# Encoder layer: attention with gated unit, cross-attention, routed experts

A Trainium2 kernel in Tile, and a series of changes to it. Each change is traced through the code, then its result is given.

The kernel normalises and transposes four 128-row tiles, then runs rotary attention together with a spatial gating unit, then cross-attention over a memory, then two-choice routing over 16 experts. Most large matrix products split each operand into high and low `F32R` halves, and `mm3` adds three products of them in PSUM. The class `Weights` streams weight chunks through raw and converted slots, and the generator `fill` slips gating matmuls between attention units. ScalarE and VectorE empty PSUM, while GpSimd issues gathers, scatters and broadcast loads. `tc.manual_schedule()` keeps each engine's instructions in the code's order, and Tile adds the waits that tile accesses and tag slots require.

## The inputs

The reference program's inputs, by name, type and shape:

~~~text
x: float32 [1, 512, 1024]
mem: float32 [1, 256, 1024]
g_mix: float32 [1, 1024]
w_in: float32 [1, 1024, 3840]
g_q: float32 [1, 64]
g_k: float32 [1, 64]
w_att_out: float32 [1, 512, 1024]
sgu_ln_g: float32 [1, 512]
sgu_ln_b: float32 [1, 512]
w_s: float32 [1, 4, 128, 128]
b_s: float32 [1, 4, 128]
w_sgu_out: float32 [1, 512, 1024]
w_out: float32 [1, 1024, 1024]
g_cross: float32 [1, 1024]
g_mem: float32 [1, 1024]
w_cq: float32 [1, 1024, 512]
w_ckv: float32 [1, 1024, 1024]
w_co: float32 [1, 512, 1024]
g_moe: float32 [1, 1024]
w_rg: float32 [1, 1024, 4]
b_rg: float32 [1, 4]
w_re: float32 [1, 1024, 16]
b_re: float32 [1, 16]
w_gate: float32 [1, 16, 1024, 512]
w_up: float32 [1, 16, 1024, 512]
w_down: float32 [1, 16, 512, 1024]
g_final: float32 [1024]
~~~

## The kernel

This version passes the check below. Parts that the changes do not touch are left out, as marked.

~~~python
from contextlib import ExitStack
import concourse.bass as bass
import concourse.tile as tile
from concourse import mybir
from concourse._compat import with_exitstack
from concourse.masks import make_identity
F32 = mybir.dt.float32
F32R = mybir.dt.float32r
BF16 = mybir.dt.bfloat16
I32 = mybir.dt.int32
U32 = mybir.dt.uint32
AF = mybir.ActivationFunctionType
ALU = mybir.AluOpType
AX = mybir.AxisListType
PSUM = bass.MemoryType.PSUM
DRAM = bass.MemoryType.DRAM
P = 128
D = 1024
S = 512
NT = S // P
KT = D // P
EPS = 1e-6
NE = 16
NM = 256
BIGI = 65536.0
NCH = 6
POOLJ = 3
RSQ_MAGIC = float(0x5F3759DF - 2 ** 31)
FILL_RATE = 1.5
NTH = 6
NPP = 3
@with_exitstack
def encoder(ctx, tc, x, mem, wf, we, wr, br, gv, gcol, gqk, rope, lngb, wsT, bs, out):
    nc = tc.nc
    V, A, G, T = nc.vector, nc.scalar, nc.gpsimd, nc.tensor
    L, R = "left", "right"
    def pool(name, bufs=1, **kw):
        return tc.tile_pool(name=name, bufs=bufs, **kw)
    const = ctx.enter_context(pool("const", side=L))
    sm = ctx.enter_context(pool("small", bufs=3, side=L))
    wpool = ctx.enter_context(pool("w", side=L))
    ps_ = ctx.enter_context(pool("ps", bufs=2, space=PSUM))
    dr = ctx.enter_context(pool("dr", space=DRAM))
    manual = ExitStack()
    manual.enter_context(tc.manual_schedule())
    def bank(tag, name, shape=(P, 512), dt=F32):
        return ps_.tile(list(shape), dt, tag=tag, name=name)
    def bcast(dst, src, n, off=0):
        G.dma_start(dst, bass.AP(tensor=src.tensor, offset=src.offset + off, ap=[[0, P], [1, n]]))
    def halves(src, k):
        v = src.rearrange("p (k c) -> p k c", k=k // 2)
        return [v[:, i] for i in range(k // 2)]
    class Weights:
        def __init__(self):
            self.order, self.raw_free, self.hl_free = [], [], []
            self.raw, self.ready, self.slots = {}, {}, {}
            self.nd = self.ncv = 0
        def add_raw(self, pl, n, tag):
            self.raw_free += [(pl, f"{tag}{i}") for i in range(n)]
        def add_hl(self, pl, n, tag):
            self.hl_free += [(pl, f"{tag}{i}") for i in range(n)]
        def issue(self, n=99):
            while self.nd < len(self.order) and self.raw_free and n > 0:
                n -= 1
                pl, tag = self.raw_free.pop(0)
                src, name, k, onpool = self.order[self.nd]
                r = pl.tile([P, 2048], F32, tag=tag, name=f"r_{name}")
                nc.sync.dma_start(r, src)
                self.raw[self.nd] = (r, (pl, tag))
                self.nd += 1
        def pump(self, n=1):
            for _ in range(n):
                self.issue()
                c, i = divmod(self.ncv, 2)
                if c not in self.raw or not self.hl_free:
                    return
                src, name, k, onpool = self.order[c]
                r, slot = self.raw[c]
                pl, tag = self.hl_free.pop(0)
                h = pl.tile([P, 1024], F32R, tag="h" + tag, name=f"h{i}_{name}")
                l = pl.tile([P, 1024], F32R, tag="l" + tag, name=f"l{i}_{name}")
                rr = r[:, i * 1024:(i + 1) * 1024]
                A.activation(h, rr, AF.Copy)
                (G if onpool else V).tensor_tensor(l, rr, h, op=ALU.subtract)
                self.ready[c, i] = list(zip(halves(h, k), halves(l, k)))
                self.slots[c, i] = (pl, tag)
                if i:
                    del self.raw[c]
                    self.raw_free.append(slot)
                self.ncv += 1
            self.issue()
        def half(self, c, i):
            while (c, i) not in self.ready:
                n0 = self.ncv
                self.pump()
                assert self.ncv > n0, (c, i, self.order[c][1])
            return self.ready[c, i]
        def chunk(self, c):
            return self.half(c, 0) + self.half(c, 1)
        def done(self, c, i, n=1):
            self.hl_free.append(self.slots.pop((c, i)))
            del self.ready[c, i]
            self.pump(n)
        def done2(self, c, n=1):
            self.done(c, 0, n)
            self.done(c, 1, n)
    W = Weights()
# ... lines 108 to 117 left out
    def add_e(e, js):
        for j in js:
            cid[e, j] = len(W.order)
            W.order.append((we[e, j], f"e{e}_{j}", 4, j == POOLJ))
    for e in range(NE + 1):
        if e < NE:
            add_e(e, range(4))
        if e:
# ... lines 126 to 131 left out
    hTH = hpool.tile([P, KT, S], F32R, name="hTH")
    hTL = hpool.tile([P, KT, S], F32R, name="hTL")
    mg_s = ExitStack()
    mg = mg_s.enter_context(pool("mg", side=L))
    at_s = ExitStack()
    at = at_s.enter_context(pool("att", side=R))
    def ct(tag, shape, name, dt=F32):
        return at.tile(shape, dt, tag=tag, bufs={"c": 4, "d": 4, "pr": 3}[tag], name=name)
    xts = [ct("d", [P, D], f"xt{t}") for t in range(NT)]
    nc.sync.dma_start(xts[0], xv[:, 0, :])
    gmix = at.tile([P, D], F32, tag="uT", name="gmix")
    bcast(gmix, gv, D)
    for t in range(1, NT):
        if t < 3:
            W.issue(1)
        nc.sync.dma_start(xts[t], xv[:, t, :])
    W.issue()
    identf = const.tile([P, P], F32, name="identf")
    make_identity(nc, identf)
    identr = const.tile([P, P], F32R, name="identr")
    V.tensor_copy(identr, identf)
    def split(dst_h, dst_l, src):
        A.activation(dst_h, src, AF.Copy)
        V.tensor_tensor(dst_l, src, dst_h, op=ALU.subtract)
    def mm3(ps, terms, first=True, last=True):
        n = len(terms)
        for i, ((ah, al), (bh, bl)) in enumerate(terms):
            T.matmul(ps, ah, bh, start=first and i == 0, stop=False)
            T.matmul(ps, ah, bl, start=False, stop=False)
            T.matmul(ps, al, bh, start=False, stop=last and i == n - 1)
    def rsqrt_core(v0, n, name):
        v1 = sm.tile([P, n], F32, tag=f"rsv{n}", name=f"v1_{name}")
        y = sm.tile([P, n], F32, tag=f"rsy{n}", name=f"y_{name}")
        t = sm.tile([P, n], F32, tag=f"rst{n}", name=f"t_{name}")
        p = sm.tile([P, n], F32, tag=f"rsp{n}", name=f"p_{name}")
        def sq(v):
            if n == 1:
                V.tensor_scalar(t, y, y, v, op0=ALU.mult, op1=ALU.mult)
            else:
                V.tensor_tensor(t, y, y, op=ALU.mult)
                V.tensor_tensor(t, t, v, op=ALU.mult)
# ... lines 173 to 178 left out
        V.scalar_tensor_tensor(y, t, -3.0, y, op0=ALU.add, op1=ALU.mult)
        return y
    RS0 = 256.0 / 9.0
    def rsqrt(src, mul, add, n, name):
        v0 = sm.tile([P, n], F32, tag=f"rsu{n}", name=f"v0_{name}")
        V.tensor_scalar(v0, src, mul * RS0, add * RS0, op0=ALU.mult, op1=ALU.add)
        return rsqrt_core(v0, n, name)
    def rms_scale(src, junk, name):
        ss = sm.tile([P, 1], F32, tag="ss", name=f"ss_{name}")
        A.activation(junk, src, AF.Square, accum_out=ss)
        return rsqrt(ss, 1.0 / D, EPS, 1, name)
    def tr4(src, g, name):
        pt = bank("T", f"pt{g}_{name}", (P, 4, P))
        for k in range(4):
            T.transpose(pt[:, k, :], src[:, (g + k) * P:(g + k + 1) * P], identf)
        return pt
    def transposed(src, dh, dl, t, name):
        for g in range(0, KT, 4):
            pt = tr4(src, g, name)
            split(dh[:, g:g + 4, t * P:(t + 1) * P], dl[:, g:g + 4, t * P:(t + 1) * P], pt)
    tabs = at.tile([P, 2, NT, 64], F32, tag="th", bufs=NTH, name="tabs")
    G.dma_start(tabs, rope)
    gqks = at.tile([P, 4, 64], F32, tag="th", bufs=NTH, name="gqks")
    bcast(gqks.rearrange("p a c -> p (a c)"), gqk, 256)
    rtab = [at.tile([P, 2, NT, 64], F32, tag="th", bufs=NTH, name=f"rtab{i}") for i in range(2)]
    def rope_tables():
        for i in range(4):
            G.tensor_tensor(rtab[i // 2][:, i % 2], tabs[:, i % 2], gqks[:, i:i + 1, :].to_broadcast([P, NT, 64]), op=ALU.mult)
    qst = mg.tile([P, 8, S], F32R, tag="m1", name="qst")
    kst = mg.tile([P, 2, 3, S], F32R, tag="m2", name="kst")
    def rope_mul(src, nh, t, i0, name):
        cc, sn = rtab[i0 // 2][:, 0], rtab[i0 // 2][:, 1]
        if nh == 2:
            o, u = (at.tile([P, nh, 64], F32, tag=f"k{i}", name=f"r{i}_{name}") for i in range(2))
        else:
            o, u = ct("pr", [P, nh, 64], f"ro_{name}"), ct("pr", [P, nh, 64], f"ru_{name}")
        V.tensor_tensor(o, src, cc[:, t:t + 1, :].to_broadcast([P, nh, 64]), op=ALU.mult)
        V.tensor_tensor(u[:, :, 0:32], src[:, :, 32:64], sn[:, t:t + 1, 0:32].to_broadcast([P, nh, 32]), op=ALU.mult)
        V.tensor_tensor(u[:, :, 32:64], src[:, :, 0:32], sn[:, t:t + 1, 32:64].to_broadcast([P, nh, 32]), op=ALU.mult)
        return o, u
    def hsl(t, k):
        return hTH[:, k, t * P:(t + 1) * P], hTL[:, k, t * P:(t + 1) * P]
    def norm(t):
        jk = ct("c", [P, D], f"jk{t}")
        rs = rms_scale(xts[t], jk, f"x{t}")
        V.scalar_tensor_tensor(jk, xts[t], rs, gmix, op0=ALU.mult, op1=ALU.mult)
        return jk
    qp, kc, khl, qhl, qsc = {}, {}, {}, {}, {}
    def kv(t):
        w = W.chunk(cid["kv"])
        ps = bank("F", f"kv{t}")
        mm3(ps[:, :256], [(hsl(t, k), w[k]) for k in range(KT)])
        kc[t] = at.tile([P, P], F32, tag="pp", bufs=NPP, name=f"kc{t}")
        A.activation(kc[t], ps[:, 0:128], AF.Copy)
        split(kst[:, :, 2, t * P:t * P + 64], kst[:, :, 2, t * P + 64:(t + 1) * P],
              ps[:, 128:256].rearrange("p (g c) -> p g c", g=2))
    def q(t):
        w = W.chunk(cid["q0"]) + W.chunk(cid["q1"])
        qp[t] = bank("OS"[t // 2], f"q{t}")
        mm3(qp[t], [(hsl(t, k), w[k]) for k in range(KT)])
    def qkchain(t):
        k3 = kc[t].rearrange("p (h c) -> p h c", c=64)
        q3 = qp[t].rearrange("p (h c) -> p h c", c=64)
        jk = at.tile([P, 2, 64], F32, tag="hjk", name=f"hjk{t}")
        A.activation(jk, k3, AF.Square)
        jq = ct("c", [P, 8, 64], f"hjq{t}")
        A.activation(jq, q3, AF.Square)
        s = sm.tile([P, 10], F32, tag="hs", name=f"hs{t}")
        ko, ku = rope_mul(k3, 2, t, 2, f"k{t}")
        qo, qu = rope_mul(q3, 8, t, 0, f"q{t}")
        V.tensor_reduce(s[:, 8:10], jk, axis=AX.X, op=ALU.add)
        V.tensor_reduce(s[:, 0:8], jq, axis=AX.X, op=ALU.add)
        G.tensor_tensor(qo, qo, qu, op=ALU.add)
        v0 = sm.tile([P, 10], F32, tag="rsu10", name=f"v0_h{t}")
        V.tensor_scalar(v0[:, 0:8], s[:, 0:8], RS0, 64.0 * EPS * RS0, op0=ALU.mult, op1=ALU.add)
        V.tensor_scalar(v0[:, 8:10], s[:, 8:10], RS0 / 64.0, EPS * RS0, op0=ALU.mult, op1=ALU.add)
        V.tensor_tensor(ko, ko, ku, op=ALU.add)
        r = rsqrt_core(v0, 10, f"h{t}")
        qsc[t] = const.tile([P, 8], F32, name=f"qsc{t}")
        V.tensor_copy(qsc[t], r[:, 0:8])
        V.tensor_tensor(ko, ko, r[:, 8:10, None].to_broadcast([P, 2, 64]), op=ALU.mult)
        kb = at.tile([P, 2, 2, 2, 64], F32R, tag="th", bufs=NTH, name=f"kb{t}")
        kh, kl = kb[:, 0], kb[:, 1]
        krb = ko[:, :, None, :].to_broadcast([P, 2, 2, 64])
        V.tensor_copy(kh, krb)
        V.tensor_tensor(kl, krb, kh, op=ALU.subtract)
        khl[t] = (kh, kl)
        o = ct("d", [P, 8, 2, 64], f"qhl{t}", F32R)
        split(o[:, :, 0], o[:, :, 1], qo)
        qhl[t] = o
    def ktr(t):
        pk = bank("T", f"pk{t}", (P, 4, P), F32R)
        for g in range(2):
            for a in range(2):
                T.transpose(pk[:, 2 * a + g, :], khl[t][a][:, g].rearrange("p a c -> p (a c)"), identr)
        A.activation(kst[:, :, 0:2, t * P:(t + 1) * P], pk.rearrange("p (a g) c -> p g a c", a=2), AF.Copy)
    def qtr(t):
        for g in range(0, 8, 4):
            pq = bank("T", f"pq{t}_{g}", (P, 4, P), F32R)
            for h in range(4):
                T.transpose(pq[:, h, :], qhl[t][:, g + h].rearrange("p a c -> p (a c)"), identr)
            A.activation(qst[:, g:g + 4, t * P:(t + 1) * P], pq, AF.Copy)
# ... lines 281 to 288 left out
        if t + 1 < NT:
            transposed(jks[t + 1], hTH, hTL, t + 1, f"x{t + 1}")
        if t == NT - 1:
            W.done2(cid["kv"])
        q(t)
        if t + 2 < NT:
            jks[t + 2] = norm(t + 2)
        if t:
            qkchain(t - 1)
    W.done2(cid["q0"])
    W.done2(cid["q1"])
    uT = at.tile([P, 4, S], F32, tag="uT", name="uT")
    vgs = {}
    lnt = {}
    def ln_consts():
        lnt["lg"] = ct("d", [P, 2, S], "lg")
        bcast(lnt["lg"].rearrange("p a c -> p (a c)"), lngb, 2 * S)
        lnt["bw"] = ct("d", [P, 2, 4, P], "bw")
        bcast(lnt["bw"][:, 0].rearrange("p a c -> p (a c)"), bs, 512)
        G.dma_start(lnt["bw"][:, 1], wsT)
    C_G = 0.7978845608028654 * 0.044715
    def gelu2(dst, ps, name):
        w = ct("pr", [P, dst.shape[-1]], f"gl_{name}")
        A.activation(w, ps, AF.Square)
        V.scalar_tensor_tensor(w, w, 1.0 / 0.044715, ps, op0=ALU.add, op1=ALU.mult)
        A.activation(w, w, AF.Tanh, scale=C_G)
        V.scalar_tensor_tensor(dst, w, 1.0, ps, op0=ALU.add, op1=ALU.mult)
    def su_units():
        for c in range(2):
            ch = cid[f"su{c}"]
            for cc in range(2):
                ps = bank("F", f"su{c}_{cc}")
                for i in range(4):
                    w = W.half(ch, i // 2)
                    mm3(ps, [((w[(2 * i + k) % 4][0][:, cc * P:(cc + 1) * P], w[(2 * i + k) % 4][1][:, cc * P:(cc + 1) * P]),
                              (hTH[:, 2 * i + k], hTL[:, 2 * i + k])) for k in range(2)], first=i == 0, last=i == 3)
                    if cc and i % 2:
                        W.done(ch, i // 2, 2)
                    if i == 3:
                        gelu2(uT[:, 2 * c + cc], ps, f"u{c}{cc}")
                    yield
    def sv_units():
        ln_consts()
        for j in range(2):
            vgs[j] = ct("d", [P, 2, S], f"vg{j}")
        for c in range(2):
            ch = cid[f"sv{c}"]
            for t in range(NT):
                ps = bank("F", f"sv{c}_{t}")
                for i in range(2):
# ... lines 339 to 344 left out
                    yield
                    if c and i:
                        ln(t)
    def ln(t):
        vg = vgs[t // 2][:, t % 2]
        st = sm.tile([P, 6], F32, tag="bst", name=f"bst{t}")
        V.bn_stats(st, vg)
        mv = sm.tile([P, 2], F32, tag="bmv", name=f"bmv{t}")
        V.bn_aggr(mv, st)
        rs = rsqrt(mv[:, 1:2], 1.0, 4.0 * EPS, 1, f"ln{t}")
        V.tensor_scalar(vg, vg, mv[:, 0:1], rs, op0=ALU.subtract, op1=ALU.mult)
        G.tensor_tensor(vg, vg, lnt["lg"][:, 0], op=ALU.mult)
        G.tensor_tensor(vg, vg, lnt["lg"][:, 1], op=ALU.add)
    def vm(t):
        vg = vgs[t // 2][:, t % 2]
        pm = bank("F", f"vm{t}")
        for g in range(4):
            T.matmul(pm[:, g * P:(g + 1) * P], vg[:, g * P:(g + 1) * P], lnt["bw"][:, 1, g], start=True, stop=True)
        tm = ct("pr", [P, 4, P], f"tm{t}")
        V.tensor_tensor(tm, pm.rearrange("p (g c) -> p g c", g=4), lnt["bw"][:, 0], op=ALU.add)
        us = uT[:, :, t * P:(t + 1) * P]
        V.scalar_tensor_tensor(us, tm, 0.5, us, op0=ALU.mult, op1=ALU.mult)
    oT = at.tile([P, 4, S], F32, name="oT")
    sst, ptt = {}, {}
    def s_unit(u):
# ... lines 370 to 374 left out
        mx = sm.tile([P, 1], F32, tag="mx", name=f"mx{u}")
        V.tensor_reduce(mx, ps, axis=AX.X, op=ALU.max)
        nm = sm.tile([P, 1], F32, tag="nm", name=f"nm{u}")
        V.tensor_scalar(nm, mx, qsc[t][:, h:h + 1], -1.0, op0=ALU.mult, op1=ALU.mult)
        sx = sm.tile([P, 1], F32, tag="sx", name=f"sx{u}")
        pr = at.tile([P, S], F32, tag="pp", bufs=NPP, name=f"p{u}")
        A.activation(pr, ps, AF.Exp, bias=nm, scale=qsc[t][:, h:h + 1], accum_out=sx)
        sst[u] = (pr, sx)
    def n_unit(u):
        pr, sx = sst[u]
        rx = sm.tile([P, 1], F32, tag="rx", name=f"rx{u}")
        V.reciprocal(rx, sx)
        V.tensor_scalar(pr, pr, rx, None, op0=ALU.mult)
    def t_unit(u):
        j, tt = divmod(u, 2)
        if tt == 0:
            ptt[j] = (ct("c", [P, 4, 256], f"pth{j}", F32R), ct("c", [P, 4, 256], f"ptl{j}", F32R))
        pt = tr4(sst[u][0], 0, f"p{u}")
        s_ = slice(tt * P, (tt + 1) * P)
        split(ptt[j][0][:, :, s_], ptt[j][1][:, :, s_], pt)
    def pv_unit(j):
        h, hf = divmod(j, 2)
        po = bank("O", f"po{j}")
        for kt in range(4):
            vv = kst[:, h // 4, 2, kt * P:(kt + 1) * P]
            T.matmul(po[:, :256], vv, ptt[j][0][:, kt], start=kt == 0, stop=False)
            T.matmul(po[:, :256], vv, ptt[j][1][:, kt], start=False, stop=kt == 3)
        ou = at.tile([64, 256], F32, tag="ou", bufs=1, name=f"ou{j}")
        A.activation(ou, po[64:128, :256], AF.Copy)
        r0 = (h % 2) * 64
        V.tensor_tensor(oT[r0:r0 + 64, h // 2, hf * 256:(hf + 1) * 256], po[0:64, :256], ou, op=ALU.add)
    gates = {}
    hS = [(hTH[:, k], hTL[:, k]) for k in range(KT)]
    def gate_units(cts):
        for ct_ in cts:
            ch = cid[f"{'ab'[ct_ % 2]}{ct_ // 2}"]
            for gi in range(2):
                w = W.half(ch, gi)
                ps = bank("F", f"g{gi}_{ct_}")
                for i in range(4):
                    mm3(ps, [(w[2 * i + k], hS[2 * i + k]) for k in range(2)], first=i == 0, last=i == 3)
                    if i == 3:
                        W.done(ch, gi)
                        th = at.tile([P, S], F32, tag="th", bufs=NTH, name=f"th{gi}_{ct_}")
# ... lines 419 to 421 left out
    def chain(*gs):
        for g in gs:
            yield from g
    NU = 8 * NT
    fill = chain(su_units(), sv_units(), gate_units(range(3)))
    nf = 0
    def run_fill(target):
        nonlocal nf
        while nf < target:
            nf += 1
            next(fill, None)
    run_fill(2)
    qkchain(NT - 1)
    for t in range(NT):
        run_fill(3 + t)
        ktr(t)
        qtr(t)
    vms = list(range(NT))
    nf0 = nf
    for sl in range(NU + 5):
        if 1 <= sl <= NU:
            n_unit(sl - 1)
        if sl < NU:
            s_unit(sl)
        run_fill(nf0 + int((sl + 1) * FILL_RATE))
        if vms and nf >= 36 + 2 * vms[0]:
            vm(vms.pop(0))
        if 2 <= sl < NU + 2:
            t_unit(sl - 2)
        if sl >= 4 and sl % 2 == 0 and (sl - 4) // 2 < NU // 2:
            pv_unit((sl - 4) // 2)
    for t in vms:
# ... lines 454 to 456 left out
    def pairsplit(tag, src, i, name):
        h_ = ct(tag, [P, 2, S], f"{name}h{i}", F32R)
        l_ = ct(tag, [P, 2, S], f"{name}l{i}", F32R)
        split(h_, l_, src[:, 2 * i:2 * i + 2])
        return [(h_[:, k], l_[:, k]) for k in range(2)]
    mgH = mg.tile([P, KT, S], F32R, tag="m1", name="mgH")
    mgL = mg.tile([P, KT, S], F32R, tag="m2", name="mgL")
# ... lines 464 to 478 left out
    def yp(cp):
        for j in range(2):
            yproj(cp, j, 0, oS)
            yproj(cp, j, 1, sS)
    sS = pairsplit("d", uT, 0, "sS") + pairsplit("d", uT, 1, "sS")
    oS = pairsplit("c", oT, 0, "oS") + pairsplit("c", oT, 1, "oS")
    yp(0)
# ... lines 486 to 492 left out
    xr = xp.tile([P, NT, D], F32, name="xr")
# ... lines 494 to 497 left out
    gmem = cr.tile([P, D], F32, tag="gain", name="gmem")
    bcast(gmem, gv, D, 2 * D)
    mT = cr.tile([P, 2, KT, NM], F32R, tag="D", name="mT")
    mj = []
    for t in range(2):
        mt = cr.tile([P, D], F32, tag="P2", bufs=2, name=f"mt{t}")
# ... lines 504 to 506 left out
    def memnorm(t):
        if t == 0:
            mjn["t"] = cr.tile([P, 2, D], F32, tag="q2", bufs=1, name="mjn")
        jk = mjn["t"][:, t]
        rs = rms_scale(mj[t], jk, f"m{t}")
        V.scalar_tensor_tensor(jk, mj[t], rs, gmem, op0=ALU.mult, op1=ALU.mult)
        mjn[t] = jk
    h2H = cr.tile([P, KT, S], F32R, tag="E", bufs=2, name="h2H")
    h2L = cr.tile([P, KT, S], F32R, tag="E", bufs=2, name="h2L")
    mS = [[(mgH[:, k, t * P:(t + 1) * P], mgL[:, k, t * P:(t + 1) * P]) for k in range(KT)] for t in range(NT)]
    gx = {}
    for n in range(2):
        pso = [bank("SO"[t // 2], f"wo{n}_{t}") for t in range(NT)]
        for c in range(2):
# ... lines 521 to 534 left out
            elif c == 0:
                for t in range(2):
                    transposed(mjn[t], mT[:, 0], mT[:, 1], t, f"m{t}")
                gx["c"] = cr.tile([P, D], F32, tag="gain", name="gcross")
                bcast(gx["c"], gv, D, D)
    def h2(t):
        jk = cr.tile([P, D], F32, tag="P2", bufs=2, name=f"xj{t}")
        rs = rms_scale(xr[:, t, :], jk, f"c{t}")
        V.scalar_tensor_tensor(jk, xr[:, t, :], rs, gx["c"], op0=ALU.mult, op1=ALU.mult)
        return jk
# ... lines 545 to 549 left out
    k2 = kv2.tile([P, 2, 4, NM], F32R, name="k2")
    v2 = kv2.tile([P, 2, 2, S], F32R, name="v2")
    def k2u(c, cc):
        ch = cid[f"k2{c}"]
        w = W.chunk(ch)
        ps = bank("F", f"k2{c}_{cc}")
        cs = slice(cc * P, (cc + 1) * P)
        mm3(ps[:, :NM], [((w[k][0][:, cs], w[k][1][:, cs]), (mT[:, 0, k], mT[:, 1, k])) for k in range(KT)])
        if cc:
            W.done2(ch)
        split(k2[:, 0, 2 * c + cc], k2[:, 1, 2 * c + cc], ps[:, :NM])
# ... lines 561 to 583 left out
    q2 = cr.tile([P, 2, 4, S], F32R, tag="q2", name="q2")
    sc2 = 128.0 ** -0.5
    def q2u(c, hf):
        sl = slice(hf * 256, (hf + 1) * 256)
        w = W.chunk(cid[f"cq{c}"])
        for cc in range(2):
            ps = bank("SO"[cc], f"q2{hf}_{c}{cc}")
            cs = slice(cc * P, (cc + 1) * P)
            mm3(ps[:, :256], [((w[k][0][:, cs], w[k][1][:, cs]), (h2H[:, k, sl], h2L[:, k, sl])) for k in range(KT)])
            split(q2[:, 0, 2 * c + cc, sl], q2[:, 1, 2 * c + cc, sl], ps[:, :256])
        if hf:
            W.done2(cid[f"cq{c}"])
    s2t, pt2 = {}, {}
    def s2u(t, hp):
# ... lines 598 to 603 left out
        mx = sm.tile([P, 2], F32, tag="mx2", name=f"mx2{nm_}")
        V.tensor_reduce(mx, ps, axis=AX.X, op=ALU.max)
        V.tensor_scalar(mx, mx, -sc2, None, op0=ALU.mult)
        if hp == 0:
            s2t[t] = cr.tile([P, 4, NM], F32, tag="P2", bufs=2, name=f"p2{t}")
        p2 = s2t[t][:, 2 * hp:2 * hp + 2]
        sx = sm.tile([P, 2], F32, tag="sx2", name=f"sx2{nm_}")
# ... lines 611 to 615 left out
    def t2u(t, hp):
        hf, tt = divmod(t, 2)
        if tt == 0 and hp == 0:
            pt2[hf] = cr.tile([P, 2, 8, 256], F32R, tag="E", bufs=2, name=f"pt2{hf}")
        pb = bank("T", f"p2T{t}_{hp}", (P, 4, P))
        for j in range(2):
            for m in range(2):
                T.transpose(pb[:, 2 * j + m, :], s2t[t][:, 2 * hp + j, m * P:(m + 1) * P], identf)
        g4 = slice(4 * hp, 4 * hp + 4)
        s_ = slice(tt * P, (tt + 1) * P)
        split(pt2[hf][:, 0, g4, s_], pt2[hf][:, 1, g4, s_], pb)
    o2 = {}
    def pv2u(hf):
        if not o2:
            o2["t"] = cr.tile([P, 2, 4, S], F32R, tag="D", name="o2")
        sl = slice(hf * 256, (hf + 1) * 256)
        for h in range(4):
            ps = bank("O", f"o2{hf}_{h}")
            mm3(ps[:, :256], [((v2[:, 0, m, h * P:(h + 1) * P], v2[:, 1, m, h * P:(h + 1) * P]),
                               (pt2[hf][:, 0, 2 * h + m], pt2[hf][:, 1, 2 * h + m])) for m in range(2)])
            split(o2["t"][:, 0, h, sl], o2["t"][:, 1, h, sl], ps[:, :256])
    rtr = ctx.enter_context(pool("rtr", side=L))
    def rt_(shape, name, dt=F32):
        return rtr.tile(shape, dt, name=name)
# ... lines 640 to 645 left out
    gmoe = cr.tile([P, D], F32, tag="gain", name="gmoe")
    bcast(gmoe, gv, D, 3 * D)
    io16 = rt_([P, NE], "io16")
    G.iota(io16, pattern=[[1, NE]], base=-99, channel_multiplier=0, allow_small_or_imprecise_dtypes=True)
    io128 = rt_([P, P], "io128", BF16)
    G.iota(io128, pattern=[[1, P]], base=0, channel_multiplier=0, allow_small_or_imprecise_dtypes=True)
# ... lines 652 to 657 left out
    G.memset(ones, 1.0)
    vals = rt_([P, NT, NE, 4], "vals", BF16)
    G.tensor_copy(vals[:, :, :, 0], pid[:, :, None].to_broadcast([P, NT, NE]))
    for t in range(NT):
        G.memset(vals[:, t, :, 1], float(t * P))
    G.memset(vals[:, :, :, 2], 1.0)
    lgt = rt_([P, NT, 20], "lgt")
    h3d = dr.tile([S, D], F32, name="h3d")
    ybuf = dr.tile([2 * S, D], F32, name="ybuf")
# ... lines 667 to 686 left out
    def wco(t):
        if t == 0:
            h3T["t"] = cr.tile([P, 2, KT, P], F32, tag="q2", name="h3T")
# ... lines 690 to 697 left out
        jk = cr.tile([P, D], F32, tag="P2", bufs=2, name=f"h3{t}")
        h3r[t] = (rms_scale(xr[:, t, :], jk, f"h3{t}"), jk)
    def rlog(t):
        rs, jk = h3r[t]
        for g in range(0, KT, 4):
            pt = tr4(xr[:, t, :], g, f"h3{t}")
            A.activation(h3T["t"][:, t % 2, g:g + 4], pt, AF.Copy)
        pl = bank("F", f"lg{t}")
        for k in range(KT):
            T.matmul(pl[:, :P], h3T["t"][:, t % 2, k], wrs[:, k], start=k == 0, stop=k == KT - 1)
        V.scalar_tensor_tensor(lgt[:, t, :], pl[:, :20], rs, brs, op0=ALU.mult, op1=ALU.add)
        V.scalar_tensor_tensor(jk, xr[:, t, :], rs, gmoe, op0=ALU.mult, op1=ALU.mult)
        G.dma_start(h3d[t * P:(t + 1) * P, :], jk)
    wco(0)
    t2u(2, 0)
# ... lines 713 to 723 left out
    def bc16(ap):
        return ap[:, :, None].to_broadcast([P, NT, NE])
    iob = io16[:, None, :].to_broadcast([P, NT, NE])
    ig = io16[:, None, 0:4].to_broadcast([P, NT, 4])
    glog, elog = lgt[:, :, 0:4], lgt[:, :, 4:20]
# ... lines 729 to 739 left out
    msk = msk.rearrange("p t g e -> p t (g e)")
    em = rt_([P, NT, NE], "em")
    V.tensor_tensor(em, elog, msk, op=ALU.mult)
    V.tensor_scalar(msk, msk, 1.0e38, -1.0e38, op0=ALU.mult, op1=ALU.add)
    V.tensor_tensor(em, em, msk, op=ALU.add)
    def top(src, name):
        m = rt_([P, NT], f"m{name}")
        V.tensor_reduce(m, src, axis=AX.X, op=ALU.max)
        c = rt_([P, NT, NE], f"c{name}")
        V.tensor_tensor(c, src, bc16(m), op=ALU.is_ge)
        V.tensor_tensor(c, c, iob, op=ALU.mult)
        i = rt_([P, NT], f"i{name}")
        V.tensor_reduce(i, c, axis=AX.X, op=ALU.min)
        V.tensor_tensor(c, iob, bc16(i), op=ALU.is_equal)
        return m, i, c
    m1, i1, oh1 = top(em, "1")
    V.scalar_tensor_tensor(em, oh1, -3.0e38, em, op0=ALU.mult, op1=ALU.add)
    m2, i2, oh2 = top(em, "2")
    M = rt_([P, NT, NE], "M", BF16)
    V.tensor_tensor(M, oh1, oh2, op=ALU.add)
    pp = bank("O", "pos")
    cnt = bank("S", "cnt")
    for t in range(NT):
        for t2 in range(t + 1):
            T.matmul(pp[:, t * NE:(t + 1) * NE], tri if t2 == t else ones, M[:, t2], start=t2 == 0, stop=t2 == t)
    for t in range(NT):
        T.matmul(cnt[:, :NE], ones, M[:, t], start=t == 0, stop=t == NT - 1)
    ihi = rt_([P, NT], "ihi")
    V.tensor_tensor(ihi, i1, i2, op=ALU.max)
    hi = rt_([P, NT, NE], "hi")
    V.tensor_tensor(hi, iob, bc16(ihi), op=ALU.is_equal)
    V.tensor_scalar(vals[:, :, :, 3], hi, 512.0, None, op0=ALU.mult)
    posm = rt_([P, NT, NE], "posm")
    V.scalar_tensor_tensor(posm, pp[:, :NT * NE].rearrange("p (t e) -> p t e", t=NT), 1.0, M, op0=ALU.add, op1=ALU.mult)
    V.tensor_scalar(posm, posm, -1.0, None, op0=ALU.add)
    cr_s_close = [kvs, cr_s]
    for s_ in cr_s_close:
        s_.close()
    mo = ctx.enter_context(pool("moe", bufs=2, side=R))
    raw3 = ctx.enter_context(pool("raw3", side=R))
    W.add_raw(raw3, 6, "ry")
    NXE = 2
    xes = []
    for i in range(NXE):
        t = mo.tile([P, D], F32, bufs=1, name=f"xe{i}")
        G.memset(t, 0.0)
        xes.append(t)
    scat = []
    def ids(name, pos_t, val_t, xe):
        oh = mo.tile([P, NT, P], BF16, tag="oh", name=f"oh_{name}")
        for t in range(NT):
            V.tensor_scalar(oh[:, t], io128, pos_t(t), None, op0=ALU.is_equal)
        pi = bank("T", f"ids_{name}")
        for t in range(NT):
            T.matmul(pi[:, :4], oh[:, t], val_t(t), start=t == 0, stop=t == NT - 1)
        c4 = sm.tile([P, 4], F32, tag="c4", name=f"c4_{name}")
        V.tensor_copy(c4, pi[:, :4])
        f = sm.tile([P, 3], F32, tag="f3", name=f"f3_{name}")
        V.tensor_scalar(f[:, 0:1], c4[:, 2:3], -BIGI, BIGI, op0=ALU.mult, op1=ALU.add)
        V.scalar_tensor_tensor(f[:, 1:2], c4[:, 0:1], c4[:, 1:2], f[:, 0:1], op0=ALU.add, op1=ALU.add)
        V.tensor_tensor(f[:, 2:3], f[:, 1:2], c4[:, 3:4], op=ALU.add)
        ix = sm.tile([P, 2], I32, tag="ix", bufs=5, name=f"ix_{name}")
        V.tensor_copy(ix, f[:, 1:3])
        G.indirect_dma_start(out=xe, out_offset=None, in_=h3d,
                             in_offset=bass.IndirectOffsetOnAxis(ap=ix[:, 0:1], axis=0),
                             bounds_check=S - 1, oob_is_err=False)
        return ix
    def xtr(name, xe):
        xh = mo.tile([P, KT, P], F32R, tag="xh", name=f"xh_{name}")
        xl = mo.tile([P, KT, P], F32R, tag="xl", name=f"xl_{name}")
        transposed(xe, xh, xl, 0, f"xt_{name}")
        return xh, xl
    def htr(name, g):
        hh = mo.tile([P, 4, P], F32R, tag="hh", bufs=1, name=f"hh_{name}")
        hl = mo.tile([P, 4, P], F32R, tag="hl", bufs=1, name=f"hl_{name}")
        split(hh, hl, tr4(g, 0, f"h_{name}"))
        return hh, hl
    def proj(ps, st, k0, w, first, last):
        mm3(ps, [((st[0][:, k0 + k], st[1][:, k0 + k]), w[k]) for k in range(len(w))], first=first, last=last)
    def scatter(name, y, ix):
        return G.indirect_dma_start(out=ybuf, out_offset=bass.IndirectOffsetOnAxis(ap=ix[:, 1:2], axis=0),
                                    in_=y, in_offset=None, bounds_check=2 * S - 1, oob_is_err=False)
    ixs, xT, gs, hT = {}, {}, {}, {}
    def ids_e(e):
        ixs[e] = ids(f"e{e}", lambda t: posm[:, t, e:e + 1], lambda t: vals[:, t, e, :], xes[e % NXE])
    ids_e(0)
    xT[0] = xtr("e0", xes[0])
    W.pump(4)
    ids_e(1)
    d = rt_([P, NT], "d")
    eg = rt_([P, NT, 4], "eg")
    gval = rt_([P, NT], "gval")
    wlo = rt_([P, NT], "wlo")
    whi = rt_([P, NT], "whi")
    def combine_weights():
        V.tensor_tensor(eg, glog, gmb, op=ALU.subtract)
# ... lines 836 to 859 left out
    posd = dr.tile([NE, P, NT], F32, name="posd")
    vald = dr.tile([NE, P, NT * 4], BF16, name="vald")
    cmax = rt_([P, 1], "cmax")
    def overflow_tables():
        V.tensor_reduce(cmax, cnt[:, :NE], axis=AX.X, op=ALU.max)
        V.tensor_copy(cmaxi, cmax)
        pse = rt_([P, NE, NT], "pse")
        G.tensor_copy(pse, posm.rearrange("p t e -> p e t"))
        vse = rt_([P, NE, NT, 4], "vse", BF16)
        G.tensor_copy(vse, vals.rearrange("p t e c -> p e t c"))
        G.dma_start(posd.rearrange("e p t -> p e t"), pse)
        G.dma_start(vald.rearrange("e p c -> p e c"), vse.rearrange("p e t c -> p e (t c)"))
    ybanks = {}
    def expert_period(e):
        if e < NE:
            gp, up = bank("S", f"g_e{e}"), bank("O", f"u_e{e}")
            for j in range(4):
                c = cid[e, j]
                for i in range(2):
                    w = W.half(c, i)
                    proj(gp if j < 2 else up, xT[e], 4 * (j % 2) + 2 * i, w, j % 2 == 0 and i == 0, j % 2 == 1 and i == 1)
                    W.done(c, i)
                    if j == 0 and i == 1 and e:
                        hT[e - 1] = htr(f"e{e - 1}", gs[e - 1])
                    if j == 2 and i == 0:
                        g = mo.tile([P, 512], F32, tag="g", name=f"g_{e}")
                        A.activation(g, gp, AF.Silu)
                        gs[e] = g
            V.tensor_tensor(gs[e], gs[e], up, op=ALU.mult)
        else:
            hT[e - 1] = htr(f"e{e - 1}", gs[e - 1])
        if e + 1 < NE:
            xT[e + 1] = xtr(f"e{e + 1}", xes[(e + 1) % NXE])
        if e + 2 < NE:
            ids_e(e + 2)
        if e:
            y = mo.tile([P, D], F32, tag="y", name=f"y_e{e - 1}")
            for n in range(2):
                c = cid[e - 1, 4 + n]
                ps = bank("F", f"y{n}_e{e - 1}")
                for i in range(2):
                    w = W.half(c, i)
                    proj(ps, hT[e - 1], 2 * i, w, i == 0, i == 1)
                    W.done(c, i)
                A.activation(y[:, n * 512:(n + 1) * 512], ps, AF.Copy)
            s_ = scatter(f"e{e - 1}", y, ixs[e - 1])
            for o in scat:
                tc.declare_no_dep(s_.ins, o.ins, reason="distinct rows")
            scat.append(s_)
    for e in range(NE + 1):
        expert_period(e)
        if e == 0:
# ... lines 912 to 914 left out
    nover = nc.values_load(cmaxi[0:1, 0:1], min_val=0, max_val=S)
    for b in range(1, NT):
        with tc.If(nover > b * P):
            with tc.For_i(0, NE, 1) as ev:
                pe = sm.tile([P, NT], F32, tag="pe", name=f"pe{b}")
                nc.sync.dma_start(pe, posd[bass.ds(ev, 1)].rearrange("a p t -> (a p) t"))
                ve = sm.tile([P, NT, 4], BF16, tag="ve", name=f"ve{b}")
                nc.sync.dma_start(ve.rearrange("p t c -> p (t c)"), vald[bass.ds(ev, 1)].rearrange("a p t -> (a p) t"))
                V.tensor_scalar(pe, pe, -float(b * P), None, op0=ALU.add)
                ix = ids(f"o{b}", lambda t: pe[:, t:t + 1], lambda t: ve[:, t, :], xes[0])
                st = xtr(f"o{b}", xes[0])
                def oc(j):
                    r = wpool.tile([P, 2048], F32, tag=f"rw{j % 2}", name=f"r_o{b}_{j}")
                    nc.sync.dma_start(r, we[bass.ds(ev, 1), j].rearrange("a p c -> (a p) c"))
                    res = []
                    for i in range(2):
                        n_ = (2 * j + i) % 6
                        h = wpool.tile([P, 1024], F32R, tag=f"hb{n_}", name=f"h{i}_o{b}_{j}")
                        l = wpool.tile([P, 1024], F32R, tag=f"lb{n_}", name=f"l{i}_o{b}_{j}")
                        split(h, l, r[:, i * 1024:(i + 1) * 1024])
                        res += list(zip(halves(h, 4), halves(l, 4)))
                    return res
                gp, up = bank("S", f"g_o{b}"), bank("O", f"u_o{b}")
                for j in range(4):
                    proj(gp if j < 2 else up, st, 4 * (j % 2), oc(j), j % 2 == 0, j % 2 == 1)
                g = mo.tile([P, 512], F32, tag="g", name=f"g_o{b}")
                A.activation(g, gp, AF.Silu)
                V.tensor_tensor(g, g, up, op=ALU.mult)
                ht = htr(f"o{b}", g)
                y = mo.tile([P, D], F32, tag="y", name=f"y_o{b}")
                for n in range(2):
                    ps = bank("F", f"y{n}_o{b}")
                    proj(ps, ht, 0, oc(4 + n), True, True)
                    A.activation(y[:, n * 512:(n + 1) * 512], ps, AF.Copy)
                scatter(f"o{b}", y, ix)
    gfin = mo.tile([P, D], F32, tag="gf", bufs=1, name="gfin")
    bcast(gfin, gv, D, 4 * D)
    ov = out.rearrange("(t p) d -> p t d", p=P)
    for t in range(NT):
        for s_, w in ((0, wlo), (1, whi)):
            yt = mo.tile([P, D], F32, tag="xh" if s_ else "xl", name=f"yt{t}_{s_}")
            nc.sync.dma_start(yt, ybuf[s_ * S + t * P:s_ * S + (t + 1) * P, :])
            V.scalar_tensor_tensor(xr[:, t, :], yt, w[:, t:t + 1], xr[:, t, :], op0=ALU.mult, op1=ALU.add)
        jk = mo.tile([P, D], F32, tag="y", name=f"fj{t}")
        rs = rms_scale(xr[:, t, :], jk, f"fin{t}")
        V.scalar_tensor_tensor(jk, xr[:, t, :], rs, gfin, op0=ALU.mult, op1=ALU.mult)
        nc.sync.dma_start(ov[:, t, :], jk)
def layouts(i):
    import numpy as np
# ... lines 964 to 967 left out
    def cols(w):
        kt, n = w.shape[0] // P, w.shape[1]
        return w.reshape(kt, P, n).transpose(1, 0, 2)
    def flat(w):
        return cols(w).reshape(P, -1)
    wq = w_in[:, :512].reshape(D, 8, 64)[:, :, perm].reshape(D, 512)
    wk = w_in[:, 512:640].reshape(D, 2, 64)[:, :, perm].reshape(D, 128)
# ... lines 975 to 994 left out
    gt, up, dn = f["w_gate"][0], f["w_up"][0], f["w_down"][0]
    we = np.empty((NE, NCH, P, 2048), gt.dtype)
    for e in range(NE):
        for j, w in enumerate((gt[e, :512], gt[e, 512:], up[e, :512], up[e, 512:], dn[e][:, :512], dn[e][:, 512:])):
            we[e, j] = flat(w)
# ... lines 1000 to 1003 left out
    colp = np.tile(np.arange(64), S // 64).astype(np.float32)
# ... lines 1005 to 1010 left out
    gq, gk = f["g_q"][0], f["g_k"][0]
    return {
        "x": f["x"][0], "mem": f["mem"][0], "wf": np.stack(ch), "we": we, "wr": c(cols(wr)),
        "br": np.concatenate([f["b_rg"][0], f["b_re"][0]]),
# ... lines 1015 to 1019 left out
_INS = ["x", "mem", "wf", "we", "wr", "br", "gv", "gcol", "gqk", "rope", "lngb", "wsT", "bs"]
def kernel(**inputs):
# ... lines 1022 to 1027 left out
    for name in _INS:
        a = _np.ascontiguousarray(lay[name])
        arrays[f"in_{name}_dram"] = a
        args.append(nc.dram_tensor(f"in_{name}_dram", a.shape, mybir.dt.from_np(a.dtype), kind="ExternalInput").ap())
    args.append(nc.dram_tensor("out_0_dram", (1, S, D), F32, kind="ExternalOutput").ap()[0])
    with tile.TileContext(nc) as tc:
        encoder(tc, *args)
    r = _run(nc, [arrays], core_ids=[0])
    return r.results[0]["out_0_dram"]
~~~

## The check

Each version is built for the chip and then run in the instruction-level simulator with its race detector on. The run must end, and the outputs must be finite and agree with the reference within bounds. A version can fail by a data race (a PSUM bank conflict among them), a semaphore race, a deadlock, NaN or inf, wrong values, a read of memory that it has not written, or a refusal by the build. The simulator fills memory that was never written with NaN and refuses most reads of bytes that still belong to an earlier tile. Tile gives a tile its slot at its first write; tiles of one tag take their slots in the order in which the code first writes them, while other ready work may be reordered; a deadlock over slots is found when the kernel is built.

## Change 1, to the kernel above

~~~diff
--- before.py
+++ after.py
@@ -785,10 +785,12 @@
         G.memset(t, 0.0)
         xes.append(t)
     scat = []
-    def ids(name, pos_t, val_t, xe):
+    def onehot(name, pos_t):
         oh = mo.tile([P, NT, P], BF16, tag="oh", name=f"oh_{name}")
         for t in range(NT):
             V.tensor_scalar(oh[:, t], io128, pos_t(t), None, op0=ALU.is_equal)
+        return oh
+    def ids(name, oh, val_t, xe):
         pi = bank("T", f"ids_{name}")
         for t in range(NT):
             T.matmul(pi[:, :4], oh[:, t], val_t(t), start=t == 0, stop=t == NT - 1)
@@ -820,9 +822,14 @@
         return G.indirect_dma_start(out=ybuf, out_offset=bass.IndirectOffsetOnAxis(ap=ix[:, 1:2], axis=0),
                                     in_=y, in_offset=None, bounds_check=2 * S - 1, oob_is_err=False)
     ixs, xT, gs, hT = {}, {}, {}, {}
+    ohs = {}
+    def oh_e(e):
+        ohs[e] = onehot(f"e{e}", lambda t: posm[:, t, e:e + 1])
     def ids_e(e):
-        ixs[e] = ids(f"e{e}", lambda t: posm[:, t, e:e + 1], lambda t: vals[:, t, e, :], xes[e % NXE])
+        ixs[e] = ids(f"e{e}", ohs[e], lambda t: vals[:, t, e, :], xes[e % NXE])
+    oh_e(0)
     ids_e(0)
+    oh_e(1)
     xT[0] = xtr("e0", xes[0])
     W.pump(4)
     ids_e(1)
@@ -881,6 +888,10 @@
                     W.done(c, i)
                     if j == 0 and i == 1 and e:
                         hT[e - 1] = htr(f"e{e - 1}", gs[e - 1])
+                    if j == 1 and i == 0 and e + 2 < NE:
+                        oh_e(e + 2)
+                    if j == 2 and i == 1 and e + 2 < NE:
+                        ids_e(e + 2)
                     if j == 2 and i == 0:
                         g = mo.tile([P, 512], F32, tag="g", name=f"g_{e}")
                         A.activation(g, gp, AF.Silu)
@@ -890,8 +901,6 @@
             hT[e - 1] = htr(f"e{e - 1}", gs[e - 1])
         if e + 1 < NE:
             xT[e + 1] = xtr(f"e{e + 1}", xes[(e + 1) % NXE])
-        if e + 2 < NE:
-            ids_e(e + 2)
         if e:
             y = mo.tile([P, D], F32, tag="y", name=f"y_e{e - 1}")
             for n in range(2):
@@ -921,7 +930,7 @@
                 ve = sm.tile([P, NT, 4], BF16, tag="ve", name=f"ve{b}")
                 nc.sync.dma_start(ve.rearrange("p t c -> p (t c)"), vald[bass.ds(ev, 1)].rearrange("a p t -> (a p) t"))
                 V.tensor_scalar(pe, pe, -float(b * P), None, op0=ALU.add)
-                ix = ids(f"o{b}", lambda t: pe[:, t:t + 1], lambda t: ve[:, t, :], xes[0])
+                ix = ids(f"o{b}", onehot(f"o{b}", lambda t: pe[:, t:t + 1]), lambda t: ve[:, t, :], xes[0])
                 st = xtr(f"o{b}", xes[0])
                 def oc(j):
                     r = wpool.tile([P, 2048], F32, tag=f"rw{j % 2}", name=f"r_o{b}_{j}")
~~~

The change splits `ids` into `onehot` and `ids`, and moves the routing of expert `e + 2` from after `xtr` into the projection loop of `expert_period(e)`. Two things are to be checked: whether each gather into `xes[e % NXE]` comes after the transposes for `xT[e]` have read that buffer, and whether every `oh` tile keeps its slot until the matmuls of its `ids` call have read it.

In `expert_period(e)`, `ids_e(e + 2)` now stands at `j == 2 and i == 1`, and its gather writes `xes[(e + 2) % NXE]`. With `NXE = 2` that is expert `e`'s buffer. Its readers are the eight transposes of `xtr` for expert `e`, issued in period `e - 1`, or before the loop for expert 0. The gather is traced behind them and waits for them. The new rows are read by `xtr` for expert `e + 2` after the projection loop of period `e + 1`, behind the gather.

Pool `mo` has `bufs=2`, so tag `oh` has two slots. The code alternates `oh_e(0)`, `ids_e(0)`, `oh_e(1)`, `ids_e(1)`, then one `oh_e(e + 2)` and one `ids_e(e + 2)` per period while `e + 2 < NE`. One tile at a time is written and unread. `oh_e(e + 2)` reuses the slot of expert `e`, whose four matmuls were issued in an earlier period or before the loop.

Tag `ix` has five slots. When expert `e + 2` writes its tile, those of `e - 1`, `e` and `e + 1` await scatters, which makes four.

Verdict: it passes the check.

Result: the version passed the check.

## Change 2, to the kernel above

~~~diff
--- before.py
+++ after.py
@@ -208,10 +208,8 @@
     kst = mg.tile([P, 2, 3, S], F32R, tag="m2", name="kst")
     def rope_mul(src, nh, t, i0, name):
         cc, sn = rtab[i0 // 2][:, 0], rtab[i0 // 2][:, 1]
-        if nh == 2:
-            o, u = (at.tile([P, nh, 64], F32, tag=f"k{i}", name=f"r{i}_{name}") for i in range(2))
-        else:
-            o, u = ct("pr", [P, nh, 64], f"ro_{name}"), ct("pr", [P, nh, 64], f"ru_{name}")
+        o = ct("pr", [P, nh, 64], f"ro_{name}")
+        u = ct("pr", [P, nh, 64], f"ru_{name}")
         V.tensor_tensor(o, src, cc[:, t:t + 1, :].to_broadcast([P, nh, 64]), op=ALU.mult)
         V.tensor_tensor(u[:, :, 0:32], src[:, :, 32:64], sn[:, t:t + 1, 0:32].to_broadcast([P, nh, 32]), op=ALU.mult)
         V.tensor_tensor(u[:, :, 32:64], src[:, :, 0:32], sn[:, t:t + 1, 32:64].to_broadcast([P, nh, 32]), op=ALU.mult)
~~~

The change makes `rope_mul` take both of its tiles from tag `pr` for keys as well as queries, in place of tags `k0` and `k1`. Two things are to be checked: whether the `pr` tiles of `gelu2` and `vm` wait only on reads issued earlier, and whether each first write of a `pr` tile in `qkchain` can get a slot without waiting on an instruction behind it.

`gelu2` makes one `pr` tile `w` and reads it last in `V.scalar_tensor_tensor(dst, w, 1.0, ps, op0=ALU.add, op1=ALU.mult)`. `vm` writes `tm` and reads it in its next instruction. Each call needs one slot and finishes with it, and both first run behind `qkchain(0)`.

`qkchain(0)` calls `rope_mul` twice, so it first writes four `pr` tiles in the order `ko`, `ku`, `qo`, `qu`. `ct` gives the tag three slots, and the first three tiles take them all. The first write of `qu`, a `V.tensor_tensor(u[:, :, 0:32], ...)`, needs a fourth.

`ku` is last read by `V.tensor_tensor(ko, ko, ku, op=ALU.add)` and `ko` by `V.tensor_tensor(kl, krb, kh, op=ALU.subtract)`, both on VectorE behind that write. `qo` is last read in `split`, behind `G.tensor_tensor(qo, qo, qu, op=ALU.add)`, which needs `qu` itself. `tc.manual_schedule()` keeps code order, and the Trainium skill (PSUM — Partial Sum Buffer) gives VectorE a strict FIFO queue. The write waits for a slot, and every read that would free one waits behind the write.

Verdict: it deadlocks.

Result: the version deadlocked.

~~~text
DeadlockException: Deadlock detected!
Tile r_sv0_556 (needed by I-557, InstDMACopy from kernel.py::68) is waiting for a slot of tag 'rw1' of pool 'w' (bufs=1); all of that tag's slots are held by r_su0_181.
Tile ru_q0_374 (needed by I-376, InstTensorTensor from kernel.py::214) is waiting for a slot of tag 'pr' of pool 'att' (bufs=3); all of that tag's slots are held by ro_k0_368, ro_q0_373, ru_k0_369.
If the tiles on a line above must be live at the same time, raise bufs= for their tag or give some of them another tag.
  line 1031, in kernel: with tile.TileContext(nc) as tc:
~~~

## Change 3, on top of change 1

~~~diff
--- before.py
+++ after.py
@@ -26,7 +26,9 @@
 NCH = 6
 POOLJ = 3
 RSQ_MAGIC = float(0x5F3759DF - 2 ** 31)
-FILL_RATE = 1.5
+FILL_RATE = 1.4
+NR3 = 6
+NR4 = 3
 NTH = 6
 NPP = 3
 @with_exitstack
@@ -295,6 +297,9 @@
             jks[t + 2] = norm(t + 2)
         if t:
             qkchain(t - 1)
+        if t >= 2:
+            ktr(t - 2)
+            qtr(t - 2)
     W.done2(cid["q0"])
     W.done2(cid["q1"])
     uT = at.tile([P, 4, S], F32, tag="uT", name="uT")
~~~

The change lowers `FILL_RATE` to 1.4, adds constants `NR3` and `NR4`, and calls `ktr(t - 2)` and `qtr(t - 2)` in the projection loop beside the existing later calls. Two things are to be checked: whether the tiles in `khl` and `qhl` keep their slots until their last transposes, and whether every fill unit is issued before the code that uses its results.

The added calls read tiles 0 and 1 in iterations 2 and 3; `qkchain` made them one iteration earlier. The later loop still transposes all four, so the last reads stay there, and the repeats store equal values in `kst` and `qst`. Tag `th` has six slots for `tabs`, `gqks`, two `rtab` and four `kb`; the last two `kb` reuse `tabs` and `gqks`, which in the printed lines only `rope_tables` reads. Tag `d` passes its four slots from `xts` to `qhl` after `norm(3)`. The next `d` and `th` tiles come from `sv_units` and `gate_units`, past fill unit 16, while `nf` is 6 at the last `qtr`.

`su_units` and `sv_units` hold 16 units each, and `vm(t)` requires `nf >= 36 + 2 * t`. From `nf0 = 6`, `6 + int((sl + 1) * 1.4)` reaches 36, 38, 40 and 42 at `sl` 21, 22, 24 and 25. `gate_units(range(3))` turns its inner loop 24 times; even at a unit per turn the total is 56. The last target, at `sl = 36`, is 57, and `yp(0)` follows the loop. No printed line reads `NR3` or `NR4`.

Verdict: it passes the check.

Result: the version passed the check.

## Change 4, to the kernel above

~~~diff
--- before.py
+++ after.py
@@ -239,7 +239,7 @@
     def qkchain(t):
         k3 = kc[t].rearrange("p (h c) -> p h c", c=64)
         q3 = qp[t].rearrange("p (h c) -> p h c", c=64)
-        jk = at.tile([P, 2, 64], F32, tag="hjk", name=f"hjk{t}")
+        jk = at.tile([P, 2, 64], F32, tag="pp", bufs=NPP, name=f"hjk{t}")
         A.activation(jk, k3, AF.Square)
         jq = ct("c", [P, 8, 64], f"hjq{t}")
         A.activation(jq, q3, AF.Square)
~~~

The change moves the scratch tile `hjk{t}` in `qkchain` from its own tag to tag `pp`, shared with `kc[t]` and the probability tiles. Two things are to be checked: whether one of the `NPP` slots can be freed for each `hjk{t}` while the `kc` tiles still to be read hold theirs, and whether `hjk{t}` keeps its slot until `V.tensor_reduce` has read it.

`transposed(jks[t + 1], hTH, hTL, t + 1, ...)` in iteration `t` fills the columns that `kv(t + 1)` reads through `hsl`. No `kv` call follows in that iteration, so `kv(t + 1)` belongs to the next one. Each iteration from 1 on ends with `qkchain(t - 1)`. At the first writes of `kc[t]` and of its `hjk` tile, every `kc` before `kc[t - 1]` and every earlier `hjk` has all its reads issued inside an earlier `qkchain`. `kc[t - 1]` and `kc[t]` hold two of three slots, and the third is free once reads already issued finish. For `qkchain(NT - 1)` only `kc[3]` is unread.

`A.activation(jk, k3, AF.Square)` writes the tile and `V.tensor_reduce(s[:, 8:10], jk, ...)` reads it. Between them the code takes tiles of tags `c`, `hs`, `k0`, `k1` and `pr`, none of tag `pp`, and a slot is freed only after its last reader.

Probability tiles start after the last `qkchain`. At `s_unit(sl)`, tiles `sl - 1` and `sl - 2` await `t_unit`, so three slots suffice. `hjk{t}` needs 512 of a slot's 2048 bytes per partition.

Verdict: it passes the check.

Result: the version passed the check.

## Change 5, to the kernel above

~~~diff
--- before.py
+++ after.py
@@ -139,7 +139,7 @@
         return at.tile(shape, dt, tag=tag, bufs={"c": 4, "d": 4, "pr": 3}[tag], name=name)
     xts = [ct("d", [P, D], f"xt{t}") for t in range(NT)]
     nc.sync.dma_start(xts[0], xv[:, 0, :])
-    gmix = at.tile([P, D], F32, tag="uT", name="gmix")
+    gmix = ct("c", [P, D], "gmix")
     bcast(gmix, gv, D)
     for t in range(1, NT):
         if t < 3:
~~~

The change allocates `gmix` from tag `c`, which has four slots, in place of tag `uT`. Two things are to be checked: whether `gmix` keeps its slot until the last `norm` call has read it, and whether the remaining slots of `c` let every `jk{t}` and `hjq{t}` be written without waiting on a read that comes later in the code.

`bcast(gmix, gv, D)` is the first write of a tag `c` tile, and `gmix` takes one of four slots. Its readers are the `V.scalar_tensor_tensor(jk, xts[t], rs, gmix, ...)` lines, one for each of the four `norm` calls. The last is `norm(3)`, called as `jks[t + 2] = norm(t + 2)` in iteration 1. A slot returns only after all accesses to its tile, so `gmix` stays whole until that instruction has read it.

The next `c` tiles are `jk0`, `jk1` and `jk2`, which take the other three slots without waiting. The fifth tile is `jk3`, in iteration 1. By then `transposed(jks[t + 1], ...)` has been issued for `jk1` in iteration 0 and for `jk2` earlier in iteration 1, so two slots depend only on reads already issued. `hjq0` follows `norm(3)` in that iteration, when `gmix` too has no read left to issue. Each `hjq{t}` is read inside its own `qkchain`, and `jk3` is transposed in iteration 2. Every slot wait points backwards in the code. `gmix` fills 4096 bytes per partition, exactly the size of a `jk` tile.

Verdict: it passes the check.

Result: the version passed the check.
